# A change to a kernel

A Trainium2 kernel in raw Bass. Each change is traced through the code before it is run; then its result is given, and at the end why.

## The inputs

From the reference program:

~~~python
D_MODEL = 1024
BATCH = 1
SEQ = 256
DEPTH = 2
CTX_LEN = 256
GRID_W = 64
EPS = 1e-6
MLA_HEADS = 4
MLA_Q_RANK = 256
MLA_KV_RANK = 128
MLA_NOPE = 64
MLA_ROPE = 32
MLA_V = 64
ROPE_BASE = 10000.0
Q_BLOCK = 128
NA_HEADS = 4
NA_DIM = 64
NA_KR = 8
NA_KC = 16
ML_HEADS = 4
ML_QK = 64
ML_V = 128
ML_CHUNK = 128
N_EXPERTS = 16
D_EXPERT = 1024
EC_FACTOR = 2
MLA_W = MLA_HEADS * MLA_V
NA_W = NA_HEADS * NA_DIM
ML_W = ML_HEADS * ML_V
IN_SIZES = (MLA_Q_RANK, MLA_KV_RANK, MLA_ROPE,
            NA_W, NA_W, NA_W,
            ML_HEADS * ML_QK, ML_HEADS * ML_QK, ML_W, ML_W, 4 * ML_HEADS,
            3 * D_MODEL)
D_IN = sum(IN_SIZES)
kernel_name = 'hybrid_mla_natten_mlstm_ecmoe_diffusion'
_drawn_inputs = setup_inputs
def setup_inputs(seed: int = 0) -> dict:
    key = jax.random.key(seed)
    ks = iter(jax.random.split(key, 32))
    nrm = lambda shape, scale: jax.random.normal(next(ks), shape, jnp.float32) * scale
    L, D = DEPTH, D_MODEL
    f_bias = jnp.linspace(3.0, 6.0, ML_HEADS)
    gate_base = jnp.concatenate([jnp.zeros(ML_HEADS), f_bias, jnp.zeros(ML_HEADS), f_bias])
    return {
        'x': nrm((BATCH, SEQ, D), 1.0),
        'c': nrm((BATCH, D), 1.0),
        'ctx': nrm((BATCH, CTX_LEN, D), 1.0),
        'c_ctx': nrm((D,), 1.0),
        'w_mod': nrm((L, D, 6 * D), 0.5 * D ** -0.5),
        'b_mod': nrm((L, 6 * D), 0.02),
        'g_pre1': 1.0 + nrm((L, D), 0.02),
        'g_post1': 1.0 + nrm((L, D), 0.02),
        'g_pre2': 1.0 + nrm((L, D), 0.02),
        'g_post2': 1.0 + nrm((L, D), 0.02),
        'w_in': nrm((L, D, D_IN), D ** -0.5),
        'g_q': 1.0 + nrm((L, MLA_Q_RANK), 0.02),
        'g_kv': 1.0 + nrm((L, MLA_KV_RANK), 0.02),
        'w_uq': nrm((L, MLA_Q_RANK, MLA_HEADS, MLA_NOPE + MLA_ROPE), MLA_Q_RANK ** -0.5),
        'w_ukv': nrm((L, MLA_KV_RANK, MLA_HEADS, MLA_NOPE + MLA_V), MLA_KV_RANK ** -0.5),
        'rpb': nrm((L, NA_HEADS, 2 * NA_KR - 1, 2 * NA_KC - 1), 0.1),
        'b_ml_gates': gate_base + nrm((L, 4 * ML_HEADS), 0.1),
        'g_ml': 1.0 + nrm((L, ML_W), 0.02),
        'w_br_mla': nrm((L, MLA_W, D), MLA_W ** -0.5),
        'w_br_na': nrm((L, NA_W, D), NA_W ** -0.5),
        'w_br_ml': nrm((L, ML_W, D), ML_W ** -0.5),
        'w_out': nrm((L, D, D), D ** -0.5),
        'w_router': nrm((L, D, N_EXPERTS), D ** -0.5),
        'w_e1': nrm((L, N_EXPERTS, D, D_EXPERT), D ** -0.5),
        'w_e3': nrm((L, N_EXPERTS, D, D_EXPERT), D ** -0.5),
        'w_e2': nrm((L, N_EXPERTS, D_EXPERT, D), D_EXPERT ** -0.5),
    }
def setup_inputs(seed=0):
    import zlib
    import numpy as np
    out = dict(_drawn_inputs(seed))
    spreads = {}
    factors = {'g_post2': 3.091, 'g_q': 7.716, 'g_kv': 2.715, 'rpb': 5.281}
    for name, (base, spread) in spreads.items():
        noise = np.random.default_rng([zlib.crc32(name.encode()), seed]).standard_normal(out[name].shape)
        drawn = base * np.exp(spread * noise) if base else spread * noise
        out[name] = jnp.asarray(drawn.astype(out[name].dtype))
    for name, factor in factors.items():
        out[name] = (out[name] * factor).astype(out[name].dtype)
    return out
~~~

## The kernel

This version passes the check below. Parts that the changes do not touch are left out, as marked.

~~~python
from contextlib import ExitStack
import numpy as np
import concourse.bass as bass
from concourse import mybir
F32 = mybir.dt.float32
ALU = mybir.AluOpType
ACT = mybir.ActivationFunctionType
AX = mybir.AxisListType
P = 128
D = 1024
KD = D // P
CTX = 256
SEQ = 256
T = CTX + SEQ
EPS = 1e-6
NEG = -1e30
GRID_W = 64
HEADS = 4
# ... lines 19 to 22 left out
NA_KR, NA_KC = 8, 16
RPB_R, RPB_C = 2 * NA_KR - 1, 2 * NA_KC - 1
ML_V = 128
N_EXP = 16
CAP = 32
GROUP = P // CAP
SLOTS = 8
SLOT = 2048
BLK = SLOT // KD
# ... lines 32 to 38 stand in the diff
    nf = ROPE // 4
    inv = (np.float32(10000.0) ** (-np.arange(nf, dtype=np.float32) / np.float32(nf))).astype(np.float32)
# ... lines 41 to 60 left out
LAYER0 = dict(
# ... lines 62 to 68 left out
    wo_ready=16, wo_taken=16, g1_ready=4, g1_taken=4, g2_ready=4, g2_taken=4, post1_rstd=4, post2_rstd=4,
    x_post1=4, x_post2=4, logit_parts=1, lgT_ready=1, logits=1, lg_shift=1, lg_exp=1, aff_ready=1, affT_tr=1, rank_ready=1, rank_tr=1,
    routed=4, weighted=1, gathered=16, gt_tr=4, gt_ready=4, xs_lat=8, xs_ctx=8, silu=N_EXP,
    hid_ready=N_EXP, hid_tr=N_EXP, hidT_ready=N_EXP, y_taken=N_EXP,
    scattered=32, ya_added=33,
# ... lines 74 to 86 stand in the diff
    loads += [("branch", layer, jp) for jp in range(2)]
    for jp in range(KD // 2):
# ... lines 89 to 101 stand in the diff
PROJECTIONS = ["gate_rows", "mq0", "mq1", "mk0", "mk1", *(f"mv{h}{t}" for h in range(2) for t in range(4)),
      "nq0", "nq1", "nk0", "nk1", *(f"nv{t}" for t in range(4)), *(f"mo{h}" for h in range(HEADS)),
# ... lines 104 to 129 left out
BASE = []
# ... lines 131 to 136 left out
def backbone(nc, x, c, ctx, c_ctx, w_mod, b_mod, g_pre1, g_post1, g_pre2, g_post2, w_in, g_q, g_kv, w_uq, w_ukv,
             rpb, b_ml_gates, g_ml, w_br_mla, w_br_na, w_br_ml, w_out, w_router, w_e1, w_e3, w_e2, rope, out):
    with ExitStack() as stack:
        def sb(name, *shape):
            return stack.enter_context(nc.sbuf_tensor(name, [P, *shape], F32))
        sems = {}
        def sem(name):
            if name not in sems:
                sems[name] = stack.enter_context(nc.semaphore(name))
            return sems[name]
# ... lines 147 to 149 left out
        gate_rows = sb("gate_rows", 4, 512)
        mod_tmp = sb("mod_tmp", 512)
        b_row = sb("b_row", 512)
        g_row = sb("g_row", 512)
        ident = sb("ident", P)
        ones = sb("ones", P)
        flip = sb("flip", P)
        mask_f = sb("mask_f", 512)
        mask_b = sb("mask_b", 640)
        rope_t = sb("rope_t", 2, SEQ)
        iota = sb("iota", CAP)
        wuq = sb("wuq", 2, HEADS, QK + ROPE)
        wukv = sb("wukv", 2, HEADS * 64)
        wrt = sb("wrt", KD, 2 * N_EXP)
        sum4 = sb("sum4", N_EXP)
        mgw = sb("mgw", KD, 16)
        krw = sb("krw", KD, ROPE)
        vrow = sb("vrow", P)
        vcol = sb("vcol", 32)
        cT = sb("cT", KD, 32)
# ... lines 170 to 179 stand in the diff
            assert at + n <= ARENA, (at, dims)
            v = arena[:, at:at + n]
            if len(dims) == 1:
                return v
            names = "abcde"[:len(dims)]
            return v.rearrange(f"p ({' '.join(names)}) -> p {' '.join(names)}",
                               **{k: d for k, d in zip(names, dims)})
# ... lines 187 to 195 left out
        E = [view(14352 + 2048 * b, 4, T) for b in range(2)]
# ... lines 197 to 216 left out
        early = [view(at, T) for at in (10240, 10752, 11264, 13824, 22544, 23056)]
        BT = view(8192, HEADS, 6, GRID_W)
        Pa = [view(11776 + 512 * b, T) for b in range(2)]
        PT = [view(12800 + 512 * b, T) for b in range(2)]
        branches = [view(14336 + SLOT * b, SLOT).rearrange("p (k n) -> p k n", k=KD) for b in range(2)]
# ... lines 222 to 227 stand in the diff
        junk_y = view(21504, D)
        xn2 = view(0, 4, D)
# ... lines 230 to 232 left out
        XST = [view(8192 + 2048 * b, KD, GROUP, 64) for b in range(2)]
# ... lines 234 to 250 left out
        ps = stack.enter_context(nc.psum_tensor("ps", [P, 8, 512], F32))
        COL_C, COL_GQ, COL_GKV, COL_GML = 0, 16, 20, 22
        def mod_col(l, vec, k, s):
            return modT[:, l, vec // 2, k % 4, 2 * (vec % 2) + k // 4, s:s + 1]
        SH1, SC1, GT1, SH2, SC2, GT2 = range(6)
        def w_slot(n):
            return ring[:, n % SLOTS, :]
        landed = [sem(f"weights_landed_{i}") for i in range(SLOTS)]
        used = sem("weights_used")
# ... lines 260 to 262 left out
        def _(sp):
# ... lines 264 to 271 left out
            def load(n, dst, src):
                if n >= SLOTS:
                    sp.wait_ge(used, n - SLOTS + 1)
                sp.dma_start(dst, src).then_inc(landed[n % SLOTS], 16)
            for l in range(2):
                n = BASE[l]
                for kind, lw, *a in weight_loads(l):
                    if kind == "branch":
                        jp = a[0]
                        if jp < 2:
                            sp.wait_ge(sem("attn_score"), before("attn_score", l) + len(layers[l].units) // 2 + 1)
                        else:
                            sp.wait_ge(sem("mg_branch"), before("mg_branch", l) + 6 * (jp - 1))
                        cols = slice(jp * BLK, (jp + 1) * BLK)
                        for k0, w in ((0, w_br_mla), (2, w_br_na), (4, w_br_ml)):
                            k1 = k0 + w.shape[1] // P
                            sp.dma_start(branches[jp % 2][:, k0:k1, :], w[lw, :, cols].rearrange("(k p) n -> p k n", p=P))\
                              .then_inc(sem(f"branch_landed_{jp % 2}"), 16)
# ... lines 290 to 308 left out
        def _(pool):
            done = [0]
            def own(ins):
                done[0] += 1
                ins.then_inc(sem("pool_own"), 1)
                pool.wait_ge(sem("pool_own"), done[0])
# ... lines 315 to 325 left out
            def mod_rows_load(o):
                l, g = MOD_GROUPS[o]
                if o:
                    pool.wait_ge(sem("mod_row"), o)
# ... lines 330 to 344 left out
            def mod_rows_wait():
                pool.wait_ge(sem("mod_rows_loaded"), rows_loaded[0])
                pool.nop().then_inc(sem("mod_rows_ready"), 1)
            def mod_rows(o):
                mod_rows_load(o)
                mod_rows_wait()
# ... lines 351 to 366 left out
            own(pool.memset(one_add[0:64, 2:3], 1.0))
            own(pool.tensor_copy(sum4[:, :], ident[:, 0:N_EXP]))
# ... lines 369 to 374 stand in the diff
            own(pool.memset(mask_b[:, :], 0.0))
# ... lines 376 to 381 left out
            pool.nop().then_inc(sem("consts_ready"), 1)
# ... lines 383 to 387 left out
            def gates_weights(l):
# ... lines 389 to 392 left out
                for d in range(2):
                    for f in range(2):
                        at = (2 * d + f) * HEADS
                        own(pool.tensor_copy(wgp[:, :, f, d, 0:HEADS], mgw[:, :, at:at + HEADS]))
                pool.nop().then_inc(sem("wgp_ready"), 1)
# ... lines 398 to 402 left out
                pool.nop().then_inc(sem("wuqr_ready"), 1)
# ... lines 404 to 407 left out
            def rel_bias(l):
                pool.wait_ge(sem("mlstm_out"), before("mlstm_out", l) + HEADS)
                for r in range(2):
                    for h in range(HEADS):
                        at = ((l * HEADS + h) * RPB_R + NA_KR - 1 - 2 - r) * RPB_C + NA_KC - GRID_W
# ... lines 413 to 415 left out
                half = NA_KC // 2
                for r in range(2):
# ... lines 418 to 421 left out
                    own(pool.affine_select(out=b, in_=b, compare_op=ALU.is_ge, fill=NEG, base=half - 1 - NA_KC,
                                           pattern=[[0, 24], [-1, GRID_W - NA_KC]], channel_multiplier=1))
                pool.nop().then_inc(sem("rel_ready"), 1)
            mod_rows_wait()
            for l in range(2):
                for f in range(2):
                    for d in range(2):
                        p0 = 64 * f + 32 * d
                        at = (2 * d + f) * HEADS
                        pool.dma_start(bml[p0:p0 + HEADS, l:l + 1], b_ml_gates[l, at:at + HEADS].rearrange("(h a) -> h a", a=1))\
# ... lines 432 to 434 left out
            mod_rows(1)
            router_load(0)
            rel_bias(0)
            for o in range(2, 5):
                mod_rows(o)
            for l, L in enumerate(layers):
# ... lines 441 to 447 stand in the diff
                    pool.wait_ge(sem("logits"), 1)
                    router_load(1)
                for si in range(L.ns):
                    for c2 in range(2):
                        g_ = aff[:, c2 * L.ns + si, :].rearrange("p (e j) -> p e j", j=1).to_broadcast([P, N_EXP, CAP])
                        own(pool.tensor_tensor(Sg[:, si, c2, :].rearrange("p (e j) -> p e j", e=N_EXP),
                                               Ssel[:, si, c2, :].rearrange("p (e j) -> p e j", e=N_EXP), g_, ALU.mult))
                pool.nop().then_inc(sem("weighted"), 1)
                if l == 0:
# ... lines 457 to 462 stand in the diff
            def next_slot():
                n = taken[0]
                taken[0] += 1
                pe.wait_ge(landed[n % SLOTS], 16 * uses(n))
                return w_slot(n)
            def transpose(o, i, n):
                return pe.transpose(o, i, ident[0:n, 0:n])
            def mod_product(o, k):
                w = next_slot()
                for j in range(4):
# ... lines 473 to 486 stand in the diff
                src = mod_tmp[:, :] if g == 0 else gate_rows[:, 2 * l + g - 1, :]
                pe.wait_ge(sem("mod_row"), o + 1)
                if o:
                    pe.wait_ge(sem("mod_col"), o)
                for b in range(4):
                    cols = slice(128 * b, 128 * b + 128) if g == 0 else paired(b)
                    mm = transpose(ps[:, 7, 128 * b:128 * b + 128], src[:, cols], P)
                mm.then_inc(sem("mod_tr"), 1)
# ... lines 495 to 510 left out
            def project(l, name, o, pairs, release=False):
# ... lines 512 to 516 left out
                for k, (a, b) in enumerate(pairs):
                    mm = pe.matmul(o(ps[:, PROJECTION_BANK[i], :]), a, b, start=k == 0, stop=k == len(pairs) - 1)
                    if k == 0 and slot_done[0]:
                        mm.then_inc(used, 1)
# ... lines 521 to 531 left out
            for l, L in enumerate(layers):
                tq = L.tq
                if l == 0:
                    pe.wait_ge(sem("ident_ready"), 1)
                    pe.wait_ge(sem("vrow_ready"), 1)
                    transpose(ps[:, 7, 0:30], vrow[0:30, :], 30).then_inc(sem("vrow_tr"), 1)
                    pe.wait_ge(sem("vcol_ready"), 1)
# ... lines 539 to 550 stand in the diff
                for name, tok in (("mq", tq), ("mk", slice(0, T))):
                    w = blk(next_slot())
# ... lines 553 to 560 left out
                for half in range(2):
                    w = blk(next_slot())
                    for t in range(4):
                        token_major(l, f"mv{half}{t}", w, t)
# ... lines 565 to 672 left out
                def turn(i):
                    kind, h, t = L.units[i]
                    nk_ = 4 if t >= 2 else 2
# ... lines 676 to 681 left out
                def values(i):
                    kind, h, t = L.units[i]
                    nk_ = 4 if t >= 2 else 2
# ... lines 685 to 693 left out
                def gate_products(n0, n1):
                    for n in range(n0, n1):
# ... lines 696 to 708 left out
                        if n and n % (2 * KD) == 0:
                            mm.then_inc(used, 1)
# ... lines 711 to 724 left out
                pe.nop().then_inc(used, 1)
                u = 0
                for jp in range(KD // 2):
                    wb = branches[jp % 2]
                    pe.wait_ge(sem(f"branch_landed_{jp % 2}"), 48 * (2 * l + jp // 2 + 1))
                    for m in range(3):
                        if jp:
                            wg = blk(next_slot())
                        for half in range(2):
                            if u >= 3:
                                pe.wait_ge(sem("mg_used"), before("mg_used", l) + u - 2)
                            cols = slice(half * P, (half + 1) * P)
                            if jp:
                                for k in range(KD):
                                    mm = pe.matmul(ps[:, u % 3, tq], wg[:, k, cols], hT[:, k, tq],
                                                   start=k == 0, stop=k == KD - 1)
                                mm.then_inc(sem("mg_gate"), 1)
                            k0, src = ((0, aT["mla"]), (2, aT["na"]), (4, mT))[m]
                            nk_ = 4 if m == 2 else 2
                            for k in range(nk_):
                                mm = pe.matmul(ps[:, 3 + u % 3, tq], wb[:, k0 + k, cols], src[:, k, tq],
                                               start=k == 0, stop=k == nk_ - 1)
# ... lines 747 to 755 stand in the diff
                        for half in range(2):
                            g = si * 2 + half
                            if which == 1 and g >= 2:
                                pe.wait_ge(sem("g1_taken"), before("g1_taken", l) + g - 1)
                            r = 32 * ((2 if which == 2 else 0) + half) + s
# ... lines 761 to 765 left out
                for t in L.chunks:
                    for nb in range(D // BLK):
                        if o >= 6:
                            pe.wait_ge(sem("wo_taken"), before("wo_taken", l) + o - 5)
                        for k in range(KD):
                            mm = pe.matmul(ps[:, o % 6, 0:BLK], merged[:, k, t * P:(t + 1) * P], wo[nb][:, k, :],
                                           start=k == 0, stop=k == KD - 1)
                            if k == 0 and t == L.chunks[-1] and nb:
                                mm.then_inc(used, 1)
                        mm.then_inc(sem("wo_ready"), 1)
                        o += 1
                    if t == L.chunks[0]:
                        if l == 0:
                            mod_turn(3)
                        pe.wait_ge(sem("mod_col"), 6 if l else 4)
# ... lines 781 to 790 stand in the diff
                for r in range(2):
                    for j in range(4):
# ... lines 793 to 796 left out
                for c2 in range(2):
                    for si, s in enumerate(L.streams):
                        t = 2 * s + c2
# ... lines 800 to 815 stand in the diff
                    mm = transpose(ps[:, 3, 32 * c2:32 * c2 + R], csum[0:R, c2 * P:(c2 + 1) * P], R)
                mm.then_inc(sem("rank_tr"), 1)
                pe.wait_ge(sem("g2_taken"), before("g2_taken", l) + 2 * L.ns)
                M, NT, NW = L.M, L.NT, L.NW
# ... lines 820 to 843 left out
                def scatter(g):
# ... lines 845 to 847 left out
                    for o in range(NB_):
                        si, c2, half = o // 4, (o // 2) % 2, o % 2
# ... lines 850 to 853 left out
                def expert_in(e, m):
                    for q in range(4):
# ... lines 856 to 871 left out
                        mm.then_inc(used, 1)
# ... lines 873 to 877 left out
                def expert_out(e):
# ... lines 879 to 881 left out
                    for q in range(4):
# ... lines 883 to 889 left out
                        mm.then_inc(used, 1)
# ... lines 891 to 893 left out
                for e in range(N_EXP + 1):
# ... lines 895 to 898 left out
                    g, at = divmod(e, GROUP)
# ... lines 900 to 913 left out
        def _(act):
            done = [0]
            def own(ins):
                done[0] += 1
                ins.then_inc(sem("act_own"), 1)
                act.wait_ge(sem("act_own"), done[0])
# ... lines 920 to 926 left out
            def mod_cols(o):
                l, g = MOD_GROUPS[o]
                act.wait_ge(sem("mod_tr"), o + 1)
                src = ps[:, 7, :].rearrange("p (b j r) -> p b j r", b=4, r=32)[:, :, :, 0:2]
                copy(modT[:, l, g, :, :, :], src).then_inc(sem("mod_col"), 1)
# ... lines 932 to 934 left out
            def norm_ctx(l, which, dst):
                n = f"n{which}"
                sc, sh = ((SC1, SH1), (SC2, SH2))[which - 1]
                for k in range(KD):
                    act.wait_ge(sem(f"{n}_tr"), before(f"{n}_tr", l) + k + 1)
                    act.activation(dst[:, k, 0:CTX], ps[:, k % 2, 0:CTX], ACT.Identity, bias=mod_col(l, sh, k, 0),
                                   scale=mod_col(l, sc, k, 0)).then_inc(sem(f"{n}_ctx"), 1)
# ... lines 942 to 948 left out
            def took(ins):
                ins.then_inc(sem("proj_taken"), 1)
# ... lines 951 to 957 left out
            for s, at in ((1, 0), (0, 8)):
                ins = copy(cT[:, :, s:s + 1], vcol[:, at:at + 8].rearrange("p (k a) -> p k a", a=1))
            ins.then_inc(sem("vcol_ready"), 1)
            exp_ln()
            for l, L in enumerate(layers):
# ... lines 963 to 969 left out
                if l == 0:
# ... lines 971 to 978 stand in the diff
                    act.activation(row[p0:p0 + 32, :], b[p0:p0 + 32, :], ACT.Identity, bias=bml[p0:p0 + 32, l:l + 1])
                    ins = act.activation(row[p0 + 32:p0 + 64, :].rearrange("p (s t) -> p s t", s=2)[:, :, ::-1],
                                         b[p0 + 32:p0 + 64, :].rearrange("p (s t) -> p s t", s=2), ACT.Identity,
                                         bias=bml[p0 + 32:p0 + 64, l:l + 1])
                took(ins)
# ... lines 984 to 994 left out
                for half in range(2):
                    for t in range(4):
                        took_plain(mv1[:, t, 2 * half:2 * half + 2, 0:ML_V],
                                   bank(l, f"mv{half}{t}")[:, 0:256].rearrange("p (h v) -> p h v", h=2))
# ... lines 999 to 1013 left out
                for t in L.chunks:
                    for h in range(HEADS):
                        ins = act.activation(E[0][:, t, 0:ML_V], hml[:, t, h, :], ACT.Square,
# ... lines 1017 to 1031 left out
                act.wait_ge(landed[n % SLOTS], 16 * uses(n))
                kr = krw[:, :, :].rearrange("p k (a b i) -> p k a b i", a=2, b=2)
                for b2 in range(2):
                    ins = copy(kr[:, :, :, b2, :], w[:, :, :, 1 - b2, :])
                ins.then_inc(sem("krw_ready"), 1)
# ... lines 1037 to 1040 left out
                act.nop().then_inc(sem("sq_ready"), 1)
# ... lines 1042 to 1069 left out
                for i in range(nu + 1):
                    if i < nu:
                        n_ = T if L.units[i][2] >= 2 else CTX
# ... lines 1073 to 1084 left out
                for u in range(24):
                    if u >= 3:
                        act.wait_ge(sem("mg_used"), before("mg_used", l) + u - 2)
                    if u >= 6:
# ... lines 1089 to 1096 stand in the diff
                    for si, s in enumerate(L.streams):
                        for half in range(2):
                            act.wait_ge(sem(f"g{which}_ready"), before(f"g{which}_ready", l) + 2 * si + half + 1)
                            copy(G[:, s, 512 * half:512 * half + 512], ps[:, gate_bank(which, 2 * si + half), :]).then_inc(sem(f"g{which}_taken"), 1)
# ... lines 1101 to 1104 left out
                for j, t in enumerate(L.chunks):
# ... lines 1106 to 1109 left out
                    if j == 0:
                        if l == 0:
                            mod_cols(3)
# ... lines 1113 to 1121 left out
                    norm_ctx(l, 2, h2T)
                act.wait_ge(sem("logit_parts"), before("logit_parts", l) + 1)
# ... lines 1124 to 1131 stand in the diff
                def gathered_ctx(g):
                    for k in range(KD):
                        b, i = divmod(k, 4)
                        if i == 0:
                            act.wait_ge(sem("gathered"), before("gathered", l) + 4 * g + 2 * b + 1)
                        ins = act.activation(XST[g % 2][:, k, :, 0:CAP],
                                             ps[:, 4 + b, i * P:(i + 1) * P].rearrange("p (e j) -> p e j", e=GROUP),
                                             ACT.Identity, bias=mod_col(l, SH2, k, 0), scale=mod_col(l, SC2, k, 0))
                        if i == 3:
                            ins.then_inc(sem("xs_ctx"), 1)
                if L.ns == 2:
                    gathered_ctx(0)
                for e in range(N_EXP + 1):
                    if e < N_EXP:
                        act.wait_ge(used, expert_load(l, e, 0, 3) + 1)
# ... lines 1147 to 1152 left out
                    g, at = divmod(e, GROUP)
                    if at == 2 and g + 1 < GROUPS and L.ns == 2:
                        gathered_ctx(g + 1)
                    if at == 3:
# ... lines 1157 to 1164 left out
        def _(dve):
            done = [0]
            def own(ins):
                done[0] += 1
                ins.then_inc(sem("dve_own"), 1)
                dve.wait_ge(sem("dve_own"), done[0])
# ... lines 1171 to 1181 stand in the diff
                a, b = dst[:, t, :], X[:, t, :]
                if which == 2:
                    a, b = a.rearrange("p (q k i) -> p q k i", q=4, k=2), b.rearrange("p (q i k) -> p q k i", q=4, k=2)
                dve.tensor_scalar(a, b, stat[:, t:t + 1], None, ALU.mult).then_inc(sem(f"{n}_xn"), 1)
            def norm_lat(l, which, hdst):
                n = f"n{which}"
                sc, sh = ((SC1, SH1), (SC2, SH2))[which - 1]
                for k in range(KD):
                    dve.wait_ge(sem(f"{n}_tr"), before(f"{n}_tr", l) + k + 1)
                    dve.tensor_scalar(hdst[:, k, CTX:T], ps[:, 2 + k % 2, 0:SEQ], mod_col(l, sc, k, 1), mod_col(l, sh, k, 1),
                                      ALU.mult, ALU.add).then_inc(sem(f"{n}_lat"), 1)
            dve.wait_ge(sem("consts_ready"), 1)
            for l, L in enumerate(layers):
                tq, nt = L.tq, L.nt
                for t in range(4):
                    norm_rows(l, 1, t, t, xn1)
# ... lines 1198 to 1205 stand in the diff
                dve.scalar_tensor_tensor(out=rA[fg, :], in0=rF[fg, :], scalar=-1.0, in1=rF[fg, :],
                                         op0=ALU.mult, op1=ALU.max).then_inc(sem("abs_f"), 1)
# ... lines 1208 to 1210 left out
                own(dve.tensor_tensor_scan(out=rF[fg, :], data0=ones[fg, 0:1].to_broadcast([64, T]), data1=rS[fg, :],
                                           initial=0.0, op0=ALU.mult, op1=ALU.add))
# ... lines 1213 to 1216 left out
                for d in range(2):
# ... lines 1218 to 1225 left out
                    ins = dve.tensor_scalar(natural(R3[:, 2, :]), plain(rM), -1.0, None, ALU.mult)
                ins.then_inc(sem("rows_ready"), 1)
                dve.wait_ge(sem("cols_ready"), before("cols_ready", l) + 1)
                def exponents(u):
# ... lines 1230 to 1233 left out
                    for s in range(4):
# ... lines 1235 to 1237 left out
                        dve.scalar_tensor_tensor(out=E[u % 2][:, s, t0 * P:t1 * P], in0=ps[:, 3 + d, t0 * P:t1 * P],
                                                 scalar=gcol[:, s, r:r + 1], in1=mask[:, m:m + (t1 - t0) * P],
                                                 op0=ALU.add, op1=ALU.min).then_inc(sem("e1_ready"), 1)
                def weigh(u):
                    h, d = L.pairs[u]
                    dve.wait_ge(sem("sc_ready"), before("sc_ready", l) + h + 1)
                    for s in range(4):
# ... lines 1245 to 1249 left out
                        ins = dve.tensor_tensor(e, sc, e, ALU.mult)
                    ins.then_inc(sem("p_ready"), 1)
                def head_out(u):
                    h, d = L.pairs[u]
                    r = 32 * d + h
                    for pi in range(nt // 2):
# ... lines 1256 to 1265 left out
                        for ti in range(2):
                            hh = hml[:, ta + ti, h, :]
                            if d == 0:
                                ins = dve.tensor_scalar(hh, b[:, ti, 0:ML_V], stat[:, 48 + ti:49 + ti], None, ALU.mult)
                            else:
                                ins = dve.scalar_tensor_tensor(out=hh, in0=b[:, ti, 0:ML_V], scalar=stat[:, 48 + ti:49 + ti],
                                                               in1=hh, op0=ALU.mult, op1=ALU.add)
                        ins.then_inc(sem("num_used"), 1)
# ... lines 1274 to 1287 left out
                dve.tensor_tensor(hv, hv, rb, ALU.mult).then_inc(sem("hn_ready"), 1)
                dve.wait_ge(sem("proj_taken"), pj_index(l, "mo3") + 1)
                for h in range(HEADS):
                    dve.wait_ge(sem("hm_tr"), before("hm_tr", l) + h + 1)
                    at = COL_GML + 4 * l + h
# ... lines 1293 to 1304 left out
                for c2 in range(2):
                    at = COL_GQ + 2 * l + c2
                    dve.scalar_tensor_tensor(out=cq[:, c2, tq], in0=cq[:, c2, tq], scalar=vcol[:, at:at + 1],
                                             in1=rs2[:, 0, tq], op0=ALU.mult, op1=ALU.mult)
                dve.scalar_tensor_tensor(out=ckv, in0=ckv, scalar=vcol[:, COL_GKV + l:COL_GKV + l + 1],
                                         in1=rs2[:, 1, :], op0=ALU.mult, op1=ALU.mult).then_inc(sem("lowrank_ready"), 1)
# ... lines 1311 to 1317 left out
                dve.tensor_tensor(ql, ql, qrt[64:96, :, :], ALU.add).then_inc(sem("roped"), 1)
# ... lines 1319 to 1349 left out
                for u in range(24):
                    jp, m, half = u // 6, (u // 2) % 3, u % 2
                    dst = merged[:, 2 * jp + half, tq]
                    dve.wait_ge(sem("mg_sig"), before("mg_sig", l) + u + 1)
                    dve.wait_ge(sem("mg_branch"), before("mg_branch", l) + u + 1)
                    if m == 0:
                        dve.tensor_tensor(dst, sg_m[u % 3][:, tq], ps[:, 3 + u % 3, tq], ALU.mult).then_inc(sem("mg_used"), 1)
                    else:
                        dve.tensor_tensor(tmp_m[:, tq], sg_m[u % 3][:, tq], ps[:, 3 + u % 3, tq], ALU.mult)\
                            .then_inc(sem("mg_used"), 1)
                        dve.wait_ge(sem("mg_used"), before("mg_used", l) + u + 1)
                        ins = dve.tensor_tensor(dst, dst, tmp_m[:, tq], ALU.add)
                        if m == 2:
                            ins.then_inc(sem("merged"), 1)
# ... lines 1364 to 1372 stand in the diff
                        dve.wait_ge(sem(f"g{which}_taken"), before(f"g{which}_taken", l) + 2 * L.streams.index(s) + 2)
                    dve.wait_ge(sem(f"post{which}_rstd"), before(f"post{which}_rstd", l) + j + 1)
                    own(dve.scalar_tensor_tensor(out=tmp, in0=Y[:, t, :], scalar=stat[:, 40 + t:41 + t], in1=G[:, s, :],
                                                 op0=ALU.mult, op1=ALU.mult))
                    dve.tensor_tensor(X[:, t, :], X[:, t, :], tmp, ALU.add).then_inc(sem(f"x_post{which}"), 1)
                    dve.wait_ge(sem(f"x_post{which}"), before(f"x_post{which}", l) + j + 1)
                for j, t in enumerate(L.chunks):
                    post(1, j, t, Ym, G1, tmp1)
                    if j:
# ... lines 1382 to 1389 stand in the diff
                lgs, af = lg[:, 0:2 * ns, :], aff[:, 0:2 * ns, :]
                def per_token(at):
                    return stat[:, at:at + 2 * ns].rearrange("p (a e) -> p a e", e=1).to_broadcast([P, 2 * ns, N_EXP])
                dve.wait_ge(sem("logits"), before("logits", l) + 1)
                own(dve.tensor_reduce(stat[:, 52:52 + 2 * ns], lgp, AX.X, ALU.max, negate=True))
                dve.tensor_tensor(lgs, lgp, per_token(52), ALU.add).then_inc(sem("lg_shift"), 1)
                dve.wait_ge(sem("lg_exp"), before("lg_exp", l) + 1)
                own(dve.tensor_reduce(stat[:, 56:56 + 2 * ns], lgs, AX.X, ALU.add))
                own(dve.reciprocal(stat[:, 60:60 + 2 * ns], stat[:, 56:56 + 2 * ns]))
                dve.tensor_tensor(af, lgs, per_token(60), ALU.mult).then_inc(sem("aff_ready"), 1)
# ... lines 1400 to 1405 left out
                own(dve.tensor_tensor_scan(out=affT[0:R, :], data0=ones[0:R, 0:1].to_broadcast([R, SEQ]), data1=msk[0:R, :],
                                           initial=0.0, op0=ALU.mult, op1=ALU.add))
                own(dve.tensor_tensor(csum[0:R, :], affT[0:R, :], msk[0:R, :], ALU.mult))
                dve.tensor_scalar(csum[0:R, :], csum[0:R, :], -1.0, None, ALU.add).then_inc(sem("rank_ready"), 1)
# ... lines 1410 to 1417 left out
                NW, NB_ = L.NW, 4 * ns
                def gathered_lat(g):
                    for k in range(KD):
# ... lines 1421 to 1423 left out
                        ins = dve.tensor_scalar(XST[g % 2][:, k, :, (ns - 1) * CAP:ns * CAP],
                                                ps[:, 6 + b, i * P:(i + 1) * P].rearrange("p (e j) -> p e j", e=GROUP),
                                                mod_col(l, SC2, k, 1), mod_col(l, SH2, k, 1), ALU.mult, ALU.add)
                        if i == 3:
                            ins.then_inc(sem("xs_lat"), 1)
                def scatter_add(g):
                    for o in range(NB_):
                        si, c2, half = o // 4, (o // 2) % 2, o % 2
                        y = Ya[:, 2 * L.streams[si] + c2, half * 512:(half + 1) * 512]
                        dve.wait_ge(sem("scattered"), before("scattered", l) + g * NB_ + (o + 1))
                        dve.tensor_tensor(y, y, ps[:, 4 + o % 4, :], ALU.add).then_inc(sem("ya_added"), 1)
                dve.wait_ge(sem("ya_added"), before("ya_added", l) + 1)
                gathered_lat(0)
                for e in range(N_EXP + 1):
                    g, at = divmod(e, GROUP)
# ... lines 1439 to 1442 left out
                    if e < N_EXP:
                        dve.wait_ge(sem("silu"), before("silu", l) + e + 1)
                        dve.wait_ge(used, expert_load(l, e, 1, 3) + 1)
                        dve.tensor_tensor(hid[:, 0:NW], sgh[:, 0:NW], ps[:, 1, 0:NW], ALU.mult)\
                            .then_inc(sem("hid_ready"), 1)
                    if e:
                        ee = (e - 1) % GROUP
                        dve.wait_ge(used, expert_load(l, e - 1, 2, 3) + 1)
                        for j in range(4):
                            si, at = y_piece(L, j)
                            ins = dve.tensor_copy(Yg[ee * CAP:(ee + 1) * CAP, si, at:at + NW],
                                                  ps[j * CAP:(j + 1) * CAP, 3, 0:NW])
                        ins.then_inc(sem("y_taken"), 1)
# ... lines 1456 to 1459 left out
                if l == 0:
# ... lines 1461 to 1469 stand in the diff
    return ring_loads(l).index(("in", l, C_CKV, C_NQ - C_CKV))
# ... lines 1471 to 1509 left out
~~~

## The check

Each version is built for the chip and then run in the instruction-level simulator with its race detector on. The run must end, and the outputs must be finite and agree with the reference within bounds. A version can fail by a data race, a semaphore race, a deadlock, NaN or inf, wrong values, a read of memory that it has not written, or a refusal by the build. The simulator fills memory that was never written with NaN and refuses most reads of bytes that still belong to an earlier tile.

## Change 1, to the kernel above

~~~diff
--- before.py
+++ after.py
@@ -32,7 +32,9 @@
 C_CQ, C_CKV, C_NQ, C_NK, C_NV = 0, 256, 416, 672, 928
 C_MQ, C_MK, C_MV, C_MO, C_MG, C_BG = 1184, 1440, 1696, 2208, 2720, 2736
 MOD_GROUPS = [(l, g) for l in range(2) for g in range(3)]
-MERGE_STEPS = 3 * KD // 2
+MERGE_UNITS = 3 * KD
+MERGE_GROUPS = [(1, 2, 3), (4, 5)]
+GROUP_UNITS = [8, 9]
 def rope_table():
     t = np.arange(SEQ)
     pos = np.stack([t // GRID_W, t % GRID_W], 0).astype(np.float32)
@@ -74,13 +76,18 @@
 )
 def before(name, l):
     return LAYER0[name] * l
-def mod_steps(step):
-    n = 3 * KD
-    return range(n * step // MERGE_STEPS, n * (step + 1) // MERGE_STEPS)
-def mod_step(o):
-    return next(s for s in range(MERGE_STEPS) if o * KD - 1 in mod_steps(s))
+def merge_mods(l, u):
+    i, at = divmod(u, GROUP_UNITS[l])
+    if i >= len(MERGE_GROUPS[l]):
+        return []
+    o = MERGE_GROUPS[l][i]
+    if l:
+        return [(o, at)] if at < KD else []
+    return [(o, k) for k in range(KD) if at == max(k - 1, 0)]
+def sum_unit(l, o):
+    return GROUP_UNITS[l] * (MERGE_GROUPS[l].index(o) + 1) - 1
 def weight_loads(layer):
-    loads = [("mod", *MOD_GROUPS[5 if layer else 0], k) for k in range(KD)]
+    loads = [] if layer else [("mod", *MOD_GROUPS[0], k) for k in range(KD)]
     loads += [("in", layer, c, BLK) for c in (C_MQ, C_MK, C_MV, C_MV + BLK, C_NQ, C_NK, C_NV, C_MO, C_MO + BLK, C_CQ)]
     loads += [("in", layer, C_CKV, C_NQ - C_CKV)]
     loads += [("in", layer, C_BG + m * D, BLK) for m in range(3)]
@@ -89,13 +96,12 @@
         for m in range(3):
             if jp:
                 loads += [("in", layer, C_BG + m * D + jp * BLK, BLK)]
-            if layer == 0:
-                loads += [("mod", *MOD_GROUPS[1 + n // KD], n % KD) for n in mod_steps(3 * jp + m)]
+            for u in (6 * jp + 2 * m - 1, 6 * jp + 2 * m):
+                if u >= 0:
+                    loads += [("mod", *MOD_GROUPS[o], k) for o, k in merge_mods(layer, u)]
         if 1 <= jp < KD // 2 - 1:
             loads += [("branch", layer, jp + 1)]
     loads += [("out", layer, nb) for nb in range(D // BLK)]
-    if layer == 0:
-        loads += [("mod", *MOD_GROUPS[4], k) for k in range(KD)]
     return loads
 def ring_loads(layer):
     return [w for w in weight_loads(layer) if w[0] != "branch"]
@@ -170,10 +176,11 @@
         modT = sb("modT", 2, 3, 4, 4, 2)
         bml = sb("bml", 2)
         one_add = sb("one_add", 3)
+        pick = sb("pick", 2, 32)
         eps_t = sb("eps_t", 1)
         stat = sb("stat", 64)
         top8 = sb("top8", 8)
-        ARENA = 23568
+        ARENA = 24080
         arena = sb("arena", ARENA)
         def view(at, *dims):
             n = int(np.prod(dims))
@@ -222,6 +229,9 @@
         merged = view(8192, KD, T)
         sg_m = [view(12288 + 512 * b, T) for b in range(3)]
         tmp_m = view(20480, T)
+        mod_acc = {0: [[view(at, 512) for at in (20992, 21504, 22016, 23568)],
+                       [view(18432 + 512 * j, 512) for j in range(4)]],
+                   1: view(4096, KD, T)[:, :, 0:CTX]}
         Ym = view(14336, 4, D)
         G1 = view(18432, 2, D)
         tmp1 = view(20480, D)
@@ -369,6 +379,9 @@
             for j in range(1, 4):
                 own(pool.tensor_tensor(sum4[:, :], sum4[:, :], ident[:, 32 * j:32 * j + N_EXP], ALU.add))
             own(pool.memset(wrt[:, :, :], 0.0))
+            own(pool.memset(pick[:, :, :], 0.0))
+            for s in range(2):
+                pool.memset(pick[:, s, s:s + 1], 1.0)
             pool.memset(cT[:, :, :], 0.0)
             pool.memset(bml[:, :], 0.0)
             pool.memset(mask_f[:, :], 0.0)
@@ -441,7 +454,6 @@
                 pool.wait_ge(sem("x_post1"), before("x_post1", l) + L.nt)
                 pool.memset(Ya[:, :, :], 0.0).then_inc(sem("ya_added"), 1)
                 if l == 0:
-                    mod_rows(5)
                     params(1)
                 pool.wait_ge(sem("routed"), before("routed", l) + 2 * L.ns)
                 if l == 0:
@@ -457,6 +469,7 @@
                     gates_weights(1)
                     v_ones(1)
                     rel_bias(1)
+                    mod_rows(5)
         @block.tensor
         def _(pe):
             taken = [0]
@@ -473,14 +486,30 @@
                     mm = pe.matmul(ps[32 * j:32 * j + 32, 6, :], cT[:, k, :], w[:, 512 * j:512 * j + 512],
                                    start=k == 0, stop=k == KD - 1, skip_group_check=True)
                 mm.then_inc(used, 1)
-            def merge_mods(step):
-                for n in mod_steps(step):
-                    o, k = 1 + n // KD, n % KD
-                    if k == 0:
-                        pe.wait_ge(sem("mod_row"), o)
-                    mod_product(o, k)
-                for o in range(1, 4):
-                    if mod_step(o) == step - 1:
+            def free_mods(l, u):
+                for o, k in merge_mods(l, u):
+                    taken[0] += 1
+                    pe.wait_ge(sem("mod_part"), KD * (o - 1) + k + 1)
+                    pe.nop().then_inc(used, 1)
+            def mod_sum(l, o):
+                pe.wait_ge(sem("mod_part"), KD * o)
+                pe.wait_ge(sem("mod_row"), o)
+                for s in ([1] if l else [0, 1]):
+                    for j in range(4):
+                        acc = mod_acc[1][:, 2 * j:2 * j + 2, :] if l else mod_acc[0][s][j]
+                        dst = ps[32 * j:32 * j + 32, 6, :]
+                        if l:
+                            dst = dst.rearrange("p (a n) -> p a n", a=2)
+                        mm = pe.matmul(dst, pick[:, s, :], acc, start=l == 1 or s == 0, stop=s == 1, skip_group_check=True)
+                mm.then_inc(sem("mod_summed"), 1)
+            def merge_unit_end(l, u):
+                if u % 2:
+                    for v in range(max(u - 2, 0), u):
+                        free_mods(l, v)
+                for o in MERGE_GROUPS[l]:
+                    if u == sum_unit(l, o):
+                        mod_sum(l, o)
+                    if u == sum_unit(l, o) + 2:
                         mod_turn(o)
             def mod_turn(o):
                 l, g = MOD_GROUPS[o]
@@ -539,12 +568,7 @@
                     for k in range(KD):
                         mod_product(0, k)
                     mod_turn(0)
-                else:
-                    for k in range(KD):
-                        mod_product(5, k)
                 norm_turn(l, 1, xn1, range(4))
-                if l:
-                    mod_turn(5)
                 pe.wait_ge(sem("wgp_ready"), before("wgp_ready", l) + 1)
                 wg_ = wgp.rearrange("p k f d h -> p k (f d h)")
                 project(l, "gate_rows", lambda b: b[:, :], [(wg_[:, k, :], hT[:, k, :]) for k in range(KD)])
@@ -747,9 +771,8 @@
                                 if k == 0 and jp and half:
                                     mm.then_inc(used, 1)
                             mm.then_inc(sem("mg_branch"), 1)
+                            merge_unit_end(l, u)
                             u += 1
-                        if l == 0:
-                            merge_mods(3 * jp + m)
                 def spread_gate(which):
                     row = gate_rows[:, 2 * l + which - 1, :]
                     for si, s in enumerate(L.streams):
@@ -781,10 +804,6 @@
                         spread_gate(1)
                 pe.wait_ge(sem("wo_ready"), before("wo_ready", l) + o)
                 pe.nop().then_inc(used, 1)
-                if l == 0:
-                    pe.wait_ge(sem("g1_taken"), 4)
-                    for k in range(KD):
-                        mod_product(4, k)
                 pe.wait_ge(sem("wo_taken"), before("wo_taken", l) + o)
                 norm_turn(l, 2, xn2, L.chunks)
                 pe.wait_ge(sem("router_loaded"), 64 * (l + 1))
@@ -800,16 +819,12 @@
                         at = (c2 * L.ns + si) * N_EXP
                         mm = pe.matmul(ps[:, 1, at:at + N_EXP], lgT[:, t * P:(t + 1) * P], sum4[:, :], start=True, stop=True)
                 mm.then_inc(sem("logits"), 1)
-                if l == 0:
-                    mod_turn(4)
                 R = N_EXP * L.ns
                 pe.wait_ge(sem("aff_ready"), before("aff_ready", l) + 1)
                 for c2 in range(2):
                     mm = transpose(ps[0:R, 2, c2 * P:(c2 + 1) * P],
                                    aff[:, c2 * L.ns:(c2 + 1) * L.ns, :].rearrange("p s e -> p (s e)"), P)
                 mm.then_inc(sem("affT_tr"), 1)
-                if l == 0:
-                    pe.wait_ge(sem("mod_col"), 5)
                 spread_gate(2)
                 pe.wait_ge(sem("rank_ready"), before("rank_ready", l) + 1)
                 for c2 in range(2):
@@ -971,8 +986,6 @@
                     mod_cols(0)
                     act.wait_ge(sem("mod_col"), 1)
                 norm_ctx(l, 1, hT)
-                if l:
-                    mod_cols(5)
                 act.wait_ge(sem("bml_loaded"), 128)
                 b = bank(l, "gate_rows")
                 for p0, row in ((0, rI), (64, rF)):
@@ -1089,8 +1102,8 @@
                         act.wait_ge(sem("mg_gate"), before("mg_gate", l) + u - 5)
                     src = early[u] if u < 6 else ps[:, u % 3, :]
                     act.activation(sg_m[u % 3][:, tq], src[:, tq], ACT.Sigmoid).then_inc(sem("mg_sig"), 1)
-                    for o in range(1, 4):
-                        if l == 0 and u % 2 and mod_step(o) == u // 2 - 1:
+                    for o in MERGE_GROUPS[l]:
+                        if u == sum_unit(l, o) + 3:
                             mod_cols(o)
                 exp_ln()
                 def gate_rows_taken(which, G):
@@ -1124,8 +1137,6 @@
                 copy(lgT[:, tq], ps[:, 0, tq]).then_inc(sem("lgT_ready"), 1)
                 act.wait_ge(sem("lg_shift"), before("lg_shift", l) + 1)
                 act.activation(lg[:, 0:2 * L.ns, :], lg[:, 0:2 * L.ns, :], ACT.Exp).then_inc(sem("lg_exp"), 1)
-                if l == 0:
-                    mod_cols(4)
                 gate_rows_taken(2, G2)
                 act.preload_act_table(ACT.Silu)
                 NW = L.NW
@@ -1171,11 +1182,35 @@
             def mod_row(o):
                 l, g = MOD_GROUPS[o]
                 dst = mod_tmp[:, :] if g == 0 else gate_rows[:, 2 * l + g - 1, :]
-                dve.wait_ge(used, mod_loaded(o))
+                if o:
+                    dve.wait_ge(sem("mod_summed"), o)
+                else:
+                    dve.wait_ge(used, KD)
                 dve.wait_ge(sem("mod_rows_ready"), o + 1)
                 own(dve.tensor_tensor(dst, ps[:, 6, :], b_row[:, :], ALU.add))
                 dve.scalar_tensor_tensor(out=dst, in0=dst, scalar=one_add[:, g:g + 1], in1=g_row[:, :],
                                          op0=ALU.add, op1=ALU.mult).then_inc(sem("mod_row"), 1)
+            def mod_part(l, o, k):
+                n = BASE[l] + ring_loads(l).index(("mod", *MOD_GROUPS[o], k))
+                done_ = KD * (o - 1) + k
+                dve.wait_ge(landed[n % SLOTS], 16 * uses(n))
+                if done_:
+                    dve.wait_ge(sem("mod_part"), done_)
+                if k == 0 and o > 1:
+                    dve.wait_ge(sem("mod_summed"), o - 1)
+                if l:
+                    pieces = [(1, mod_acc[1], w_slot(n).rearrange("p (a n) -> p a n", a=KD))]
+                else:
+                    a, b = mod_acc[0]
+                    pieces = [(1, view(18432, SLOT), w_slot(n)), (0, view(20992, 1536), w_slot(n)[:, 0:1536]),
+                              (0, a[3], w_slot(n)[:, 1536:SLOT])]
+                for s, acc, w in pieces:
+                    if k:
+                        ins = dve.scalar_tensor_tensor(out=acc, in0=w, scalar=cT[:, k, s:s + 1], in1=acc,
+                                                       op0=ALU.mult, op1=ALU.add)
+                    else:
+                        ins = dve.tensor_scalar(acc, w, cT[:, k, s:s + 1], None, ALU.mult)
+                ins.then_inc(sem("mod_part"), 1)
             def norm_rows(l, which, j, t, dst):
                 n = f"n{which}"
                 dve.wait_ge(sem(f"{n}_rstd"), before(f"{n}_rstd", l) + j + 1)
@@ -1198,8 +1233,6 @@
                 if l == 0:
                     mod_row(0)
                     dve.wait_ge(sem("mod_col"), 1)
-                else:
-                    mod_row(5)
                 norm_lat(l, 1, hT)
                 dve.wait_ge(sem("proj_taken"), pj_index(l, "gate_rows") + 1)
                 fg = slice(64, 128)
@@ -1364,9 +1397,13 @@
                             dve.wait_ge(sem("merged"), before("merged", l) + 2 * jp + half + 1)
                         else:
                             own(ins)
-                    for o in range(1, 4):
-                        if l == 0 and u % 2 and mod_step(o) == u // 2:
+                    for o in MERGE_GROUPS[l]:
+                        if u == sum_unit(l, o) + 1:
                             mod_row(o)
+                    for o, k in merge_mods(l, u):
+                        mod_part(l, o, k)
+                if l == 0:
+                    mod_row(3)
                 def post(which, j, t, Y, G, tmp):
                     s = t // 2
                     if t % 2 == 0:
@@ -1382,8 +1419,6 @@
                         norm_rows(l, 2, j - 1, L.chunks[j - 1], xn2)
                 norm_rows(l, 2, nt - 1, L.chunks[-1], xn2)
                 norm_lat(l, 2, h2T)
-                if l == 0:
-                    mod_row(4)
                 ns = L.ns
                 R = N_EXP * ns
                 lgp = ps[:, 1, 0:2 * R].rearrange("p (a e) -> p a e", e=N_EXP)
@@ -1461,9 +1496,6 @@
                     dve.wait_ge(sem("x_post2"), 4)
 def uses(n):
     return n // SLOTS + 1
-def mod_loaded(o):
-    l = 1 if o == 5 else 0
-    return BASE[l] + ring_loads(l).index(("mod", *MOD_GROUPS[o], KD - 1)) + 1
 def gate_step(f, nu):
     return next(i for i in range(nu) if (f + 1) * KD <= 6 * KD * (i + 1) // nu)
 def krw_load(l):
~~~

### Trace

1. Hunks in order.
- Constants: `MERGE_UNITS`, `MERGE_GROUPS=[(1,2,3),(4,5)]`, `GROUP_UNITS=[8,9]`.
- `merge_mods`, `sum_unit`, `weight_loads`: mod loads follow merge units, and groups 4 and 5 move to layer 1's merge.
- SBUF: `pick` [P,2,32], `ARENA` 24080, `mod_acc`.
- Pool: memsets of `pick`; `mod_rows(5)` moves to the end of layer 0.
- PE: `free_mods` (nop on `used`), `mod_sum` (bank 6, `mod_summed`), `merge_unit_end`, `mod_turn` (bank 7). The products of groups 4 and 5 go.
- ACT: `mod_cols` positions.
- DVE: `mod_part` (ring slots, `mod_part`) and `mod_row` positions.

2. Schedule. In layer 0, group o=1 has at=0 with k=0,1, then at=1..6 with k=2..7, and at=7 with none. The sums come at u=7, 15, 23. `mod_row` runs at 8 and 16, then explicitly for o=3 after the loop. `mod_turn` runs at 9 and 17, and `mod_turn(3)` stays in the chunk loop. `mod_cols` runs at 10 and 18, then the kept `mod_cols(3)`. In layer 1, o=4 has k=0..7 at u=0..7, sum 8, row 9, turn 10, cols 11. Group 5 has sum 17, row 18, turn 19, cols 20. Each group is summed, turned and copied once.

3. Do the mod counts hold? `done_ = KD*(o-1)+k` is 0 for (1,0), 23 for (3,7), 24 for (4,0) and 39 for (5,7). Parts are issued in that order, so each wait is for all earlier parts. `mod_sum(1)` waits for 8, which DVE reaches at u=6, before PE's end of unit 7. The sum for o also waits `mod_row >= o`: for o=2 at u=15, row 1 was made at u=8; for o=4, row 3 was made after layer 0's loop. No cycle.

4. Accumulator reuse: (2,0) at u=8 waits `mod_summed >= 1`, and so does the `mod_row(1)` ahead of it. (5,0) at u=9 waits for 4. Closed by `dve.wait_ge(sem("mod_summed"), o - 1)`.

5. Load order against takes. For q=3jp+m the loads are wg(q), then units 2q-1 and 2q. PE takes wg(q), and at u=2q+1 frees v in `range(max(u-2,0),u)`, which is 2q-1 and 2q. At u=1 that is v=0; at u=23 it is 21 and 22. Unit 23 has no loads in either layer. The ring numbers agree.

6. Deadlock over the ring? A q holds about 3 loads and the ring holds 8. DVE at unit 2q+1 needs loads just after wg(q+1), while everything before q is free. PE at u=2q+1 waits for DVE's unit 2q, which needs `mg_branch` of 2q and of no later unit. `branch` jp=2 waits for 6 `mg_branch`, reached with earlier loads alone. No cycle.

7. Pool: `mod_rows(5)` waits `mod_row >= 5`, made at layer 1 u=9. It stands after `params(1)`, `gates_weights(1)`, `v_ones(1)` and `rel_bias(1)`, so nothing printed that layer 1 needs before its merge is held. `mod_rows(4)` waits for 4, made after layer 0's merge. Closed.

8. Values. `acc[p,n]` sums `w*cT[:,k,s]` over k, and the matmul with `pick[:,s,:]` sums over partitions into row s and adds 0 to the other rows. In layer 0, s=0 has `start=True` per quadrant and s=1 adds. The Trainium skill's "PSUM — Partial Sum Buffer" says clearing is per bank and written quadrant, so the four j do not disturb each other. In layer 1 only s=1 runs, with start true; `[:, 2j:2j+2, :]` of 256 gives columns 512j to 512j+511. Correct.

9. Memory in layer 0: 18432..20480, 20992..22528 and 23568..24080 avoid `tmp_m` (20480..20992), `early` (22544..23568), `branches` (to 18432), `merged` and `sg_m`. The places of `aT` and `mT` are left out. `G1` and `tmp1` overlay the accumulators later, but `g1_ready` comes from PE after `mod_sum(3)`. In layer 1 the ctx columns of view(4096,KD,T) are used; the merge reads `hT[:, k, tq]` and `src[:, k, tq]`, latents only.

10. Space in bytes, taking `ring` 65536 and `X` 16384: arena 96320, gate_rows 8192, mod_tmp/b_row/g_row 6144, ident/ones/flip 1536, masks 4608, rope_t 2048, iota 128, wuq 4096, wukv 2048, wrt 1024, sum4 64, mgw 512, krw 1024, vrow 512, vcol 128, cT 1024, modT 768, pick 256, stat 256 and small ones 56. The total is 212664 against about 212,800. It fits unless an unseen line (147-149) holds another buffer.

11. `pick`: the single-column memsets follow an `own` memset and precede `own(pool.memset(mask_b...))` and `consts_ready`. PE reads it after `mod_part`, and DVE waited for `consts_ready`. The operands of `scalar_tensor_tensor` are SBUF fp32 with a [P,1] scalar, which is legal.

12. Release of slots: is the nop ordered behind earlier `used` increments? Unit 7 (jp=1, half=1) has `if k == 0 and jp and half: mm.then_inc(used,1)`, which frees wg(3). At its end `free_mods(l,5)` and `(l,6)` do `pe.wait_ge(sem("mod_part"), ...)` then `pe.nop().then_inc(used, 1)`. The last `mod_part` awaited comes from DVE unit 6, which needs `mg_branch` of unit 6 only. Nothing makes PE wait for unit 7's matmul.

13. The same page states that a nop is a sequencer instruction whose increment can fire while earlier matmuls are in flight. So the nop for mod slot n+1 can raise `used` to the value meant for wg slot n. SP's `wait_ge(used, n - SLOTS + 1)` can then be met by either increment, and the DMA could overwrite wg while unit 7 reads it. The kept code waits first: `pe.wait_ge(sem("wo_ready"), ...)` stands before its nop. DVE's parts of 4096 elements normally finish after unit 7's matmuls, so values would probably still be right; the order is by timing only. The same occurs at each odd u from 7 where mods are freed, in both layers.

14. Banks 6 and 7: `mod_turn` waits `mod_row` and `mod_col`, and `spread_gate(1)` waits `mod_col` 4 or 6. No collision is seen. DVE's layer 1 reads of `modT` follow `g1_taken`, after ACT's copies.

15. Weighing: counts, ring order and arithmetic close. The one open order is the nop on `used` behind the wg matmul's increment. It is possible rather than certain on every schedule, and whether it is reported depends on the detector holding nops apart from matmul completion. The forecast is a semaphore race on `used`, with a pass as the near alternative.

Verdict before the run: it fails with a semaphore race (chance of passing: 46 in 100).

### Result

The version failed with a semaphore race.

~~~text
SemaphoreRace: SP (I-133) waits for semaphore $108 weights_used >= 29, which can be met by PE (I-2366) (incremented it to 29) and also by PE (I-2369) (incremented it to 30): on hardware the wait may pass after either.
~~~

## Trying a fix

Steps 12 and 13 found this fault. The increment of `weights_used` to 29 is unit 7's matmul freeing the gate slot; that to 30 is the first nop of `free_mods(l, 5)`. The nop needs unit 7's `mg_branch`, which follows that matmul on PE.

~~~diff
--- before.py
+++ after.py
@@ -505,4 +505,5 @@
             def merge_unit_end(l, u):
                 if u % 2:
+                    pe.wait_ge(sem("mg_branch"), before("mg_branch", l) + u + 1)
                     for v in range(max(u - 2, 0), u):
                         free_mods(l, v)
~~~

The wait stands at every odd unit in both layers, so each nop follows the increment on that unit's last matmul, and with it the earlier gate-slot release. The kept `wo_ready` wait orders its nop in the same way. PE waits only for matmuls it has already issued, so no cycle arises, and no count or space changes. The remaining risk is a fault this one hid, chiefly in accumulator places that overlay left-out views. Chance of passing: 77 in 100.

The patched version passed the check.

The run confirms that the wait added to `merge_unit_end` cures the fault; the patched version was not run on a chip. It keeps the whole change. PE gives up issuing past an odd unit until that unit's last branch matmul completes. The wait is more than needed at units 1, 3 and 5, where no gate slot is released, and at units 19, 21 and 23 of layer 1, where no mod slot is.

## Why change 1 failed

Here, where each increment of `weights_used` is 1, an increment that a wait did not count is safe only when it is ordered after that wait or after the increments counted. By the PSUM page a nop's increment is no completion signal for earlier matmuls, and a wait for DVE's part of unit 5 or 6 does not order the nop after unit 7's matmul. A chip could therefore overwrite gate weights still being read. Before the change, the increments behind a gate slot's in layer 0's merge came from `mod_product` matmuls.

The trace in hindsight. The forecast was right. Step 12 decided it: it found that the `mod_part` waits before the nops do not depend on unit 7's matmuls. Step 13 supplied the rule and the harm to the gate slot. The failing run settles step 15's doubt whether the detector holds nops apart from matmul completion. The places of `aT` and `mT` in step 9, and step 10's sizes of `ring` and `X`, rested on left-out lines; the patched version passed with these places and sizes unchanged. Step 13's "normally finish after unit 7's matmuls" was a guess at timing, which no run measured; the first nop needs only DVE's unit 5 part.

To carry over. When slot releases on one PE semaphore move from matmuls to nops, check whether a matmul's release just ahead is still in flight; a wait on another engine's work does not order it unless that work depends on the matmul.
